# A change to a kernel

A Trainium2 kernel in Tile. Each change is traced through the code before it is run; then its result is given, and at the end why.

## The inputs

From the reference program:

~~~python
D_MODEL = 1024
BATCH = 1
SEQ = 256
DEPTH = 2
PLE_DIM = 256
HEAD_DIM = 64
DIFF_HEADS = 4
DSA_HEADS = 8
IDX_HEADS = 8
IDX_DIM = 64
TOPK_MAX = 256
N_GROUPS = 4
EXPERTS_PER_GROUP = 8
TOP_K_IN_GROUP = 2
D_EXPERT = 256
ROPE_THETA = 500000.0
ROT_DIM = HEAD_DIM // 4
Q_BLOCK = 128
LN_EPS = 1e-5
NEG_INF = -1e30
ALPHA = (2 * DEPTH) ** 0.25
BETA = (8 * DEPTH) ** -0.25
DIFF_WIDTH = DIFF_HEADS * 2 * HEAD_DIM
DSA_WIDTH = DSA_HEADS * HEAD_DIM
SPLIT_SIZES = (DIFF_WIDTH, DIFF_WIDTH, DIFF_WIDTH, DSA_WIDTH, DSA_WIDTH, DSA_WIDTH,
               IDX_HEADS * IDX_DIM, IDX_DIM, IDX_HEADS, D_MODEL, D_MODEL)
W_IN_COLS = sum(SPLIT_SIZES)
kernel_name = 'hybrid_diffattn_dsa_hiermoe_deepnorm'
_drawn_inputs = setup_inputs
def setup_inputs(seed: int = 0) -> dict:
    key = jax.random.key(seed)
    ks = jax.random.split(key, 24)
    L, D = DEPTH, D_MODEL
    G, E, F = N_GROUPS, EXPERTS_PER_GROUP, D_EXPERT
    nrm = lambda k, shape, scale: jax.random.normal(k, shape, jnp.float32) * scale
    return {
        'x': nrm(ks[0], (BATCH, SEQ, D), 1.0),
        'p': nrm(ks[1], (L, BATCH, SEQ, PLE_DIM), 1.0),
        'positions': jnp.broadcast_to(jnp.arange(SEQ, dtype=jnp.int32), (BATCH, SEQ)),
        'w_in': nrm(ks[2], (L, D, W_IN_COLS), D ** -0.5),
        'diff_lambda': nrm(ks[3], (L, 4, HEAD_DIM), 0.1),
        'diff_subln_g': 1.0 + nrm(ks[4], (L, 2 * HEAD_DIM), 0.01),
        'w_branch_diff': nrm(ks[5], (L, DIFF_WIDTH, D), DIFF_WIDTH ** -0.5),
        'w_branch_dsa': nrm(ks[6], (L, DSA_WIDTH, D), DSA_WIDTH ** -0.5),
        'w_out': nrm(ks[7], (L, D, D), BETA * D ** -0.5),
        'ln1_g': 1.0 + nrm(ks[8], (L, D), 0.01),
        'ln1_b': nrm(ks[9], (L, D), 0.01),
        'w_route_group': nrm(ks[10], (L, D, G), D ** -0.5),
        'b_route_group': nrm(ks[11], (L, G), 0.01),
        'w_route_expert': nrm(ks[12], (L, D, G * E), D ** -0.5),
        'b_route_expert': nrm(ks[13], (L, G * E), 0.01),
        'w_exp_gate': nrm(ks[14], (L, G, E, D, F), D ** -0.5),
        'w_exp_up': nrm(ks[15], (L, G, E, D, F), D ** -0.5),
        'w_exp_down': nrm(ks[16], (L, G, E, F, D), BETA * F ** -0.5),
        'w_ple': nrm(ks[17], (L, PLE_DIM, D), BETA * PLE_DIM ** -0.5),
        'w_ple_gate': nrm(ks[18], (L, D, D), D ** -0.5),
        'ln2_g': 1.0 + nrm(ks[19], (L, D), 0.01),
        'ln2_b': nrm(ks[20], (L, D), 0.01),
    }
def setup_inputs(seed=0):
    import zlib
    import numpy as np
    out = dict(_drawn_inputs(seed))
    spreads = {}
    factors = {'diff_lambda': 3.643,
     'diff_subln_g': 8.0,
     'ln1_g': 3.157,
     'ln1_b': 2.774,
     'b_route_group': 5.384,
     'b_route_expert': 6.103,
     'ln2_g': 3.479,
     'ln2_b': 3.238}
    for name, (base, spread) in spreads.items():
        noise = np.random.default_rng([zlib.crc32(name.encode()), seed]).standard_normal(out[name].shape)
        drawn = base * np.exp(spread * noise) if base else spread * noise
        out[name] = __import__('jax').numpy.asarray(drawn.astype(out[name].dtype))
    for name, factor in factors.items():
        out[name] = (out[name] * factor).astype(out[name].dtype)
    return out
~~~

## The kernel

This version passes the check below. Parts that the changes do not touch are left out, as marked.

~~~python
import math
from contextlib import ExitStack
import numpy as np
import concourse.bass as bass
import concourse.tile as tile
from concourse import mybir
from concourse.bass import ds
from concourse._compat import with_exitstack
F32 = mybir.dt.float32
F32R = mybir.dt.float32r
BF16 = mybir.dt.bfloat16
I32 = mybir.dt.int32
AF = mybir.ActivationFunctionType
OP = mybir.AluOpType
AX = mybir.AxisListType
PSUM = bass.MemoryType.PSUM
D = 1024
S = 256
DEPTH = 2
P = 128
KT = D // P
TT = S // P
HD = 64
ROT = 16
HALF = 8
THETA = 500000.0
TOPK = 64
NG, EPG = 4, 8
NE = NG * EPG
FE = 256
PLE = 256
EPS = 1e-5
NEG = -1e30
GONE = -3e38
TAKEN = -3.2e38
ALPHA = (2 * DEPTH) ** 0.25
FAR = 1000.0
NFIX = 6
NBIG = 12
SEC = ["iq", "sq", "sk", "sv", "dq", "dk", "dv", "ga0", "ga1", "gb0", "gb1"]
N_IN = 4 * len(SEC)
O_BR = N_IN
O_OUT = O_BR + 8
O_PLE = O_OUT + 8
O_PLG = O_PLE + 2
O_EXP = O_PLG + 8
N_SLOT = O_EXP + 6 * NE
class Arena:
    def __init__(self, n):
        self.n, self.clock, self.low = n, 0, n
        self.free_at = {b: b - n for b in range(n)}
    def take(self, load, young):
        assert self.free_at, "the arena is full"
        order = sorted(self.free_at, key=self.free_at.get)
        b = order[0] if load else order[max(0, len(order) - 1 - young)]
        del self.free_at[b]
        self.low = min(self.low, len(self.free_at))
        return b
    def give(self, b):
        self.clock += 1
        assert b not in self.free_at
        self.free_at[b] = self.clock
@with_exitstack
def tile_hybrid_trunk(ctx: ExitStack, tc: tile.TileContext, x_in, xT_in, pT_in, pos_in, ws, wik, wrt, lnv,
                      brt, lamv, sublnv, out, places=46, t2b=4, young=4, gsb=1, hTb=2, silb=2, nring=5, early=(4, 5, 6), nahead=4, apart=8, npre=36, wA=1, wB=1, wC=1, wD=1, wE=3, inorder=2, e0=3, e1=3,  nearly_=0, peng_=1, ifat=10, im=0, df=0, dh=15, nol=0, diag=1, rpool='0000', lastemb=1, lastat=6, pre_if=((0,4),(0,5)), engs=None, nemb=1, nwarm=9, nfine=2, nah=4, o1=False, o2=True, o3=True, o4=True, order2=True, pa=2, pb=7, f1=True):
    nc = tc.nc
    V, A, G = nc.vector, nc.scalar, nc.gpsimd
    class Tensor:
        last = None
        def matmul(self, *a, **k):
            self.last = nc.tensor.matmul(*a, **k)
        def transpose(self, *a, **k):
            self.last = nc.tensor.transpose(*a, **k)
    PE = Tensor()
    def behind(*instructions):
        c = ExitStack()
        for i in instructions:
            if i is not None:
                c.enter_context(tc.issue_after(i.ins))
        return c
    def in_turn():
        return tc.issue_after(PE.last.ins)
    cp = ctx.enter_context(tc.tile_pool(name="cp", bufs=1))
    wk = ctx.enter_context(tc.tile_pool(name="wk", bufs=2))
    ps = ctx.enter_context(tc.tile_pool(name="ps", bufs=4, space=PSUM))
    cnt = [0]
    def nm(s):
        cnt[0] += 1
        return f"{s}_{cnt[0]}"
    def acc():
        return ps.tile([P, 512], F32, tag="acc", bufs=4, name=nm("acc"))
    def bank():
        return ps.tile([P, 512], F32, tag="mm", bufs=4, name=nm("mm"))
    def wt(shape, dt, tag, bufs):
        return wk.tile(shape, dt, tag=tag, bufs=bufs, name=nm(tag))
    arena = Arena(places)
    class Held:
        def __init__(self, shape, dt=F32, load=False, place=None):
            self.b = arena.take(load, young) if place is None else place
            self.t = wk.tile([P, 1024], dt, tag=f"a{self.b}", bufs=1, name=nm("a"))
            if len(shape) == 2:
                names = "a b"
                self.v = self.t[:, :shape[0] * shape[1]].rearrange("p (a b) -> p a b", a=shape[0])
            else:
                self.v = self.t[:, :shape[0]]
        def free(self):
            arena.give(self.b)
    def free(*hs):
        for h in hs:
            h.free()
    def load(l, i, shape):
        r = Held(shape, load=True)
        nc.sync.dma_start(r.t, ws[l, i])
        return r
    class Split:
        def __init__(self, nb):
            self.hi = [Held([4, S], F32R) for _ in range(nb // 4)]
            self.lo = [Held([4, S], F32R) for _ in range(nb // 4)]
        def get(self, k, t):
            ts = slice(t * P, (t + 1) * P)
            return self.hi[k // 4].v[:, k % 4, ts], self.lo[k // 4].v[:, k % 4, ts]
        def put(self, q, t, src):
            ts = slice(t * P, (t + 1) * P)
            split(self.hi[q].v[:, :, ts], self.lo[q].v[:, :, ts], src)
        def free(self):
            free(*self.hi, *self.lo)
    def t2(shape, dt=F32):
        return wt(shape, dt, "t2", t2b)
    def bcast_load(src, offset, n, t):
        nc.sync.dma_start(t, bass.AP(tensor=src.tensor, offset=src.offset + offset, ap=[[0, P], [1, n]]))
    copied = [None, None]
    def split(hi, lo, src, eng=V):
        copied[0] = A.activation(hi, src, AF.Copy)
        copied[1] = eng.tensor_tensor(lo, src, hi, op=OP.subtract)
    if nwarm:
        z = t2([P, 512], BF16)
        V.memset(z, 0.0)
        b = bank()
        for _ in range(nwarm):
            PE.matmul(b, z[:, :P], z, start=True, stop=True)
        A.activation(wt([P, 1], F32, "one", 1), z[:, :1], AF.Sin)
    xT = Split(KT)
    ahead, ready = [], []
    nearly, peng = nearly_, peng_
    x0 = [Held([4, S]) for _ in range(2)]
    for k in range(0, KT, 2):
        w = Held([2, 512], load=True)
        ahead.append(w)
        step = 1 if k < nfine else 2
        for i in range(0, 2, step):
            c = slice(k % 4 + i, k % 4 + i + step)
# ... lines 152 to 157 left out
    identr = cp.tile([P, P], F32R, name="identr")
    ident = identr.bitcast(F32)
    identb = cp.tile([P, P], BF16, name="identb")
    trib = cp.tile([P, P], BF16, name="trib")
    onesb = cp.tile([P, P], BF16, name="onesb")
    cmb = cp.tile([P, P + S], BF16, name="cmb")
    iom = cp.tile([P, P], F32, name="iom")
    kbon = cp.tile([P, NE], F32, name="kbon")
    krank = cp.tile([P, NE], F32, name="krank")
    kid = cp.tile([P, 2], F32, name="kid")
    caps = cp.tile([1, NE], F32, name="caps")
    mhalf = cp.tile([P, 4], F32, name="mhalf")
    nlams = cp.tile([P, DEPTH], F32, name="nlams")
    cs = cp.tile([P, TT, HALF], F32, name="cs")
    sn = cp.tile([P, TT, HALF], F32, name="sn")
    def causal(t):
        return cmb[:, P * t:P * t + P * (t + 1)]
    def constants():
        posi = cp.tile([P, TT], I32, name="posi")
# ... lines 177 to 202 left out
        posf = cp.tile([P, TT], F32, name="posf")
# ... lines 204 to 217 left out
        PIF = 3.14159250259
# ... lines 219 to 226 left out
    def factors(lv):
        lp = t2([P, DEPTH, 2, HD])
        lvv = lv.v.rearrange("p (l a b d) -> p l a b d", l=DEPTH, a=2, b=2)
        le = wt([P, DEPTH, 2], F32, "le", 1)
        for l in range(DEPTH):
            V.tensor_tensor(lp[:, l], lvv[:, l, :, 0, :], lvv[:, l, :, 1, :], op=OP.mult)
        lv.free()
        V.tensor_reduce(le, lp, axis=AX.X, op=OP.add)
        A.activation(le, le, AF.Exp)
        V.tensor_tensor(nlams, le[:, :, 1], le[:, :, 0], op=OP.subtract)
        for l in range(DEPTH):
            V.tensor_scalar(nlams[:, l:l + 1], nlams[:, l:l + 1], -(0.8 - 0.6 * math.exp(-0.3 * l)), None, op0=OP.add)
    def mm3(o, xs, wh, wl, start, stop):
        PE.matmul(o, xs[0], wh, start=start, stop=False)
        PE.matmul(o, xs[0], wl, start=False, stop=False)
        PE.matmul(o, xs[1], wh, start=False, stop=stop)
    def parts(w, ring=None, eng=V, old=False):
        if ring:
            ring.append(ring.pop(0))
        r = Held([2, 512], F32R, load=old, place=ring[-1] if ring else None)
        split(r.v[:, 0, :], r.v[:, 1, :], w, eng)
        return r
    def proj(l, first, nk, xs, apart=0, ahead=(), ready=()):
        o = [acc() for _ in range(TT)]
        late = []
        def mm(t, kt, w):
            mm3(o[t], xs.get(kt, t), w.v[:, 0, :], w.v[:, 1, :], kt == 0, kt == nk - 1)
        for s in range(nk // 2):
# ... lines 255 to 270 left out
        for kt, w in late:
            mm(1, kt, w)
            w.free()
        return o
    def small_T(o, xs, kt, wh, wl):
        hi, lo = xs.hi[kt // 4].v[:, kt % 4, :], xs.lo[kt // 4].v[:, kt % 4, :]
        PE.matmul(o, wh, hi, start=kt == 0, stop=False)
        PE.matmul(o, wl, hi, start=False, stop=False)
        PE.matmul(o, wh, lo, start=False, stop=kt == KT - 1)
    def transpose4(src, xs, q, t):
        b = bank()
        for j in range(4):
            PE.transpose(b[:, j * P:(j + 1) * P], src[:, j * P:(j + 1) * P], ident)
        xs.put(q, t, b.rearrange("p (j q) -> p j q", j=4))
    def wide(i, l):
        r = Held([D])
        nc.sync.dma_start(r.v[0:1], lnv[l, i:i + 1])
        G.partition_broadcast(r.v, r.v[0:1])
        return r
    def halves(x):
        return [[x[t].v[:, h * 512:(h + 1) * 512] for h in range(2)] for t in range(TT)]
    class Norm:
        def __init__(self, z, y, g, b, done, resid=None):
            self.z, self.y, self.g, self.b, self.done, self.resid = z, y, g, b, done, resid
            self.st = wt([P, TT, 2, 6], F32, "st", 1)
            self.mv = wt([P, TT, 2], F32, "mv", 1)
            self.rs = wt([P, TT, 1], F32, "rs", 1)
        def stats(self, t):
            for h in range(2):
                if self.resid:
                    self.resid(t, h)
                V.bn_stats(self.st[:, t, h, :], self.z[t][h])
            V.bn_aggr(self.mv[:, t, :], self.st[:, t])
            V.tensor_scalar(self.rs[:, t], self.mv[:, t, 1:2], EPS, None, op0=OP.add)
            return G.tensor_tensor(self.rs[:, t], self.rs[:, t], mhalf[:, :1], op=OP.pow)
        def apply(self, t, ordered=False):
            i = None
            for h in range(2):
                c = slice(h * 512, (h + 1) * 512)
                y = self.y[t].v[:, c]
                with behind(i if ordered else None):
                    V.scalar_tensor_tensor(y, self.z[t][h], self.mv[:, t, 0:1], self.g[:, c], op0=OP.subtract, op1=OP.mult)
                i = V.scalar_tensor_tensor(y, y, self.rs[:, t], self.b[:, c], op0=OP.mult, op1=OP.add)
                self.done(t, h)
            return i
    def rope(q, nh, E):
        cb = cs[:, :, None, :].to_broadcast([P, TT, nh, HALF])
        sb = sn[:, :, None, :].to_broadcast([P, TT, nh, HALF])
        qa, qb = q[:, :, :, 0:HALF], q[:, :, :, HALF:ROT]
        r = t2([P, 4, TT, 8, HALF])
        E.tensor_tensor(r[:, 0, :, :nh], qa, cb, op=OP.mult)
        E.tensor_tensor(r[:, 1, :, :nh], qb, sb, op=OP.mult)
        E.tensor_tensor(r[:, 2, :, :nh], qb, cb, op=OP.mult)
        E.tensor_tensor(r[:, 3, :, :nh], qa, sb, op=OP.mult)
        E.tensor_tensor(qa, r[:, 0, :, :nh], r[:, 1, :, :nh], op=OP.subtract)
        E.tensor_tensor(qb, r[:, 2, :, :nh], r[:, 3, :, :nh], op=OP.add)
    def heads_T(o, scale, late=False):
        q, qT = Held([TT, 512]), Held([4, S])
        for t in range(TT):
            A.activation(q.v[:, t, :], o[t], AF.Copy)
        rope(q.v.rearrange("p t (h d) -> p t h d", d=HD), 8, V)
        def turned_():
            for t in range(TT):
                b = bank()
                for j in range(4):
                    PE.transpose(b[:, j * P:(j + 1) * P], q.v[:, t, j * P:(j + 1) * P], ident)
                A.activation(qT.v[:, :, t * P:(t + 1) * P], b.rearrange("p (j q) -> p j q", j=4), AF.Copy, scale=scale)
            q.free()
# ... lines 339 to 344 left out
    for l in range(DEPTH):
# ... lines 346 to 352 left out
        def index_key():
# ... lines 354 to 368 left out
            bv = b[:, :TT * 72].rearrange("p (t n) -> p t n", t=TT)
            A.activation(ik[:, :, 0, :], bv[:, :, :HD], AF.Copy)
            V.tensor_scalar(iw, bv[:, :, HD:], float(8 ** -0.5), None, op0=OP.mult)
            rope(ik[:, :, 0:1, :], 1, V)
            V.tensor_copy(ik[:, :, 1, :], ik[:, :, 0, :])
            b = bank()
            for t in range(TT):
                PE.transpose(b[:, t * P:(t + 1) * P], ik[:, t].rearrange("p a d -> p (a d)"), ident)
            A.activation(ikT, b[:, :S], AF.Copy)
        smask = wt([P, TT, S], BF16, "sil", silb)
        iw = wt([P, TT, 8], F32, "iw", 1)
        ikT = wt([P, S], F32, "hT", hTb)
        def index_mask(iq, t):
            nk = P * (t + 1)
            sc = t2([P, S])
            per = 512 // nk
            ts = slice(t * P, (t + 1) * P)
            first = True
            for h0 in range(0, 8, 2 * per):
                bb = [bank(), bank()]
                for i in range(per):
                    for s in range(2):
                        PE.matmul(bb[s][:, i * nk:(i + 1) * nk], iq.v[s * 64:(s + 1) * 64, h0 // 2 + i, ts],
                                  ikT[s * 64:(s + 1) * 64, :nk], start=True, stop=True)
                for s in range(2):
                    r = t2([P, 512])
                    A.activation(r, bb[s], AF.Relu, scale=float(HD ** -0.5))
                    for i in range(per):
                        h = h0 + 2 * i + s
                        V.scalar_tensor_tensor(sc[:, :nk], r[:, i * nk:(i + 1) * nk], iw[:, t, h:h + 1],
                                               causal(t) if first else sc[:, :nk], op0=OP.mult, op1=OP.add)
                        first = False
            m8 = wt([P, 8], F32, "m8", 2)
            for r in range(TOPK // 8):
# ... lines 403 to 406 left out
        def scores(qT, kT, t, j0, per, mask):
# ... lines 408 to 411 left out
            if n == nk:
                mk = mask[:, None, :].to_broadcast([P, per, nk])
                for s in range(2):
                    PE.matmul(bb[s].rearrange("p (a k) -> p a k", k=nk), identb, mk, start=True, stop=False)
            for i in range(per):
                for s in range(2):
                    PE.matmul(bb[s][:, i * nk:(i + 1) * nk], qT.v[s * 64:(s + 1) * 64, j0 + i, ts],
                              kT.v[s * 64:(s + 1) * 64, j0 + i, :nk], start=n < nk, stop=n == nk and i == per - 1)
                if n < nk:
                    for s in range(2):
                        PE.matmul(bb[s][:, (i + 1) * nk - n:(i + 1) * nk], identb, mask, start=False, stop=True)
            return bb
        def softmax_rows(b, per, nk, sums):
            mx = wt([P, 4], F32, "mx", 4)
            V.tensor_reduce(mx[:, :per], b.rearrange("p (a k) -> p a k", k=nk), axis=AX.X, op=OP.max, negate=True)
            e = t2([P, 512])
            for i in range(per):
                A.activation(e[:, i * nk:(i + 1) * nk], b[:, i * nk:(i + 1) * nk], AF.Exp, bias=mx[:, i:i + 1],
                             accum_out=sums[i])
            return e
        def keys_first(e, n):
            b = bank()
            for j in range(n):
                PE.transpose(b[:, j * P:(j + 1) * P], e[:, j * P:(j + 1) * P], ident)
            eT = t2([P, 512])
            A.activation(eT[:, :n * P], b[:, :n * P], AF.Copy)
            return eT
        def projected_values(o):
            r = Held([TT, 512])
            for t in range(TT):
                A.activation(r.v[:, t, :], o[t], AF.Copy)
            return r
        def sparse(sq, sk, sv, ybT, t):
            nk = P * (t + 1)
            per = 512 // nk
            sums = wt([P, 2, 4], F32, "sums", 2)
            yb = bank()
            for j0 in range(0, 4, per):
                bb = scores(sq, sk, t, j0, per, smask[:, t, :nk])
                eT = []
                for s in range(2):
                    e = softmax_rows(bb[s], per, nk, [sums[:, s, j0 + i:j0 + i + 1] for i in range(per)])
                    V.reciprocal(sums[:, s, j0:j0 + per], sums[:, s, j0:j0 + per])
                    for i in range(per):
                        c = slice(i * nk, (i + 1) * nk)
                        V.tensor_scalar(e[:, c], e[:, c], sums[:, s, j0 + i:j0 + i + 1], None, op0=OP.mult)
                    eT.append(keys_first(e, 4))
                for i in range(per):
                    for kb in range(t + 1):
                        c = (i * (t + 1) + kb) * P
                        for s in range(2):
                            h = 2 * (j0 + i) + s
                            PE.matmul(yb[s * HD:(s + 1) * HD, (j0 + i) * P:(j0 + i + 1) * P],
                                      sv.v[:, kb, h * HD:(h + 1) * HD], eT[s][:, c:c + P], start=kb == 0, stop=kb == t)
            ybT.put(0, t, yb.rearrange("p (j q) -> p j q", j=4))
        def diff(dq, dk, dv, yaT, t):
# ... lines 468 to 473 left out
            for j0 in range(0, 4, per):
                bb = scores(dq, dk, t, j0, per, causal(t)[:, t * P:] if diag else causal(t))
                e0 = softmax_rows(bb[0], per, nk, [s0[:, j0 + i:j0 + i + 1] for i in range(per)])
                e1 = softmax_rows(bb[1], per, nk, [s1[:, j0 + i:j0 + i + 1] for i in range(per)])
                js = slice(j0, j0 + per)
                V.reciprocal(cf[:, js], s1[:, js])
                V.scalar_tensor_tensor(cf[:, js], cf[:, js], nlam, s0[:, js], op0=OP.mult, op1=OP.mult)
                for i in range(per):
                    c = slice(i * nk, (i + 1) * nk)
                    V.scalar_tensor_tensor(e0[:, c], e1[:, c], cf[:, j0 + i:j0 + i + 1], e0[:, c], op0=OP.mult,
                                           op1=OP.add)
                eT = keys_first(e0, 4)
                for i in range(per):
                    h = j0 + i
                    for kb in range(t + 1):
                        c = (i * (t + 1) + kb) * P
                        PE.matmul(ya[:, h * P:(h + 1) * P], eT[:, c:c + P], dv.v[:, kb, h * P:(h + 1) * P],
                                  start=kb == 0, stop=kb == t)
            V.reciprocal(s0, s0)
            y = t2([P, 512])
            yv = y.rearrange("p (h d) -> p h d", d=P)
            V.tensor_tensor(yv, ya.rearrange("p (h d) -> p h d", d=P), s0[:, :, None].to_broadcast([P, 4, P]),
                            op=OP.mult)
            y2 = t2([P, 512])
            V.tensor_tensor(y2, y, y, op=OP.mult)
            ms = wt([P, 4], F32, "ms", 2)
# ... lines 500 to 505 left out
        def gate(h, i):
            g = Held([TT, 512])
            o = proj(l, 28 + 8 * i + 4 * h, KT, xT)
            for t in range(TT):
                A.activation(g.v[:, t, :], o[t], AF.Sigmoid)
            return g
        qs = float(HD ** -0.5)
        index_key()
        def then(o, *qs):
            for q in qs:
                if hasattr(q, "later"):
                    with in_turn():
                        q.later()
            return o
# ... lines 520 to 531 left out
        iq.free()
        dq = heads_T(proj(l, 16, KT, xT), qs, dh & 4)
        ybT = Split(4)
        if l == 0:
            with tc.issue_after(copied[0].ins):
                factors(lv)
        sparse(sq, sk, sv, ybT, 0)
        dk = heads_T(then(proj(l, 20, KT, xT), dq), 1.0, dh & 8)
        sparse(sq, sk, sv, ybT, 1)
        free(sq, sk, sv)
        dv = projected_values(then(proj(l, 24, KT, xT), dk))
        yaT = Split(4)
        sg = wt([P, P], F32, "sg", 1)
        bcast_load(sublnv, l * P, P, sg)
        V.tensor_scalar(sg, sg, 1.0 - (0.8 - 0.6 * math.exp(-0.3 * l)), None, op0=OP.mult)
        gates = [gate(0, 0)]
# ... lines 548 to 551 left out
        br = wt([P, 36], F32, "br", 1)
        bcast_load(brt, l * 36, 36, br)
        pT = wt([P, 2, S], F32, "pT", 1)
        nc.sync.dma_start(pT, pT_in[l])
        if l == 0:
            x = [Held([D], load=True) for _ in range(TT)]
            for t in range(TT):
                nc.sync.dma_start(x[t].v, x_in[:, t, :])
# ... lines 560 to 565 left out
        for h in range(2):
            o = proj(l, O_BR + 4 * h + 2, 4, ybT)
            ms = [t2([P, 512]) for _ in range(TT)]
            for t in range(TT):
                V.tensor_tensor(ms[t], o[t], gates[2 * h + 1].v[:, t, :], op=OP.mult)
            o = proj(l, O_BR + 4 * h, 4, yaT)
            for t in range(TT):
                m = t2([P, 512])
                V.tensor_tensor(m, o[t], gates[2 * h].v[:, t, :], op=OP.mult)
                V.tensor_tensor(m, m, ms[t], op=OP.add)
# ... lines 576 to 579 left out
        lng, lnb = wide(0, l), wide(1, l)
        wr36 = Held([KT, 36])
        nc.sync.dma_start(wr36.v, wrt[l])
        o = [None, None]
        for h in range(2):
            o[h] = proj(l, O_OUT + 4 * h, KT, mT, apart * h)
        mT.free()
        for b in ring:
            arena.give(b)
        one = wt([P, 1], F32, "one", 1)
        A.activation(one, gates[3].v[:, 1, 0:1], AF.Exp)
        free(*gates[2:])
        def add_mix(t, h):
            xv = x[t].v[:, h * 512:(h + 1) * 512]
            V.scalar_tensor_tensor(xv, xv, ALPHA, o[h][t], op0=OP.mult, op1=OP.add)
        wple = {}
        class Embed:
            def __init__(self, q):
                self.q = q
                self.w = [load(l, O_PLG + 2 * q + k4, [4, 256]) for k4 in range(2)]
                if q % 2 == 0:
                    wple[q // 2] = load(l, O_PLE + q // 2, [4, 256])
            def run(self, t):
                self.products(t)
                self.gate()
                self.add(t)
            def products(self, t, some=range(KT + 2)):
                q, ts = self.q, slice(t * P, (t + 1) * P)
                if 0 in some:
                    self.b = bank()
                b = self.b
                for k in some:
                    if k < KT:
                        PE.matmul(b[:, :256], xtT[k // 4].v[:, k % 4, ts], self.w[k // 4].v[:, k % 4, :], start=k == 0,
                                  stop=False)
                    else:
                        PE.matmul(b[:, 256:], pT[:, k - KT, ts], wple[q // 2].v[:, 2 * (q % 2) + k - KT, :], start=False,
                                  stop=k == KT + 1)
            def gate(self):
                b = self.b
                g = wt([P, 256], F32, "sil", silb)
                A.activation(g, b[:, :256], AF.Sigmoid)
                V.tensor_tensor(g, g, b[:, 256:], op=OP.mult)
                e = t2([P, 2, 256], F32R)
                split(e[:, 0, :], e[:, 1, :], g)
                self.e = e
            def add(self, t):
                q, e = self.q, self.e
                yq = ya[t][q // 2][:, (q % 2) * 256:(q % 2 + 1) * 256]
                for i in range(2):
                    PE.matmul(yq, identr, e[:, i, :], start=False, stop=False)
                if t == TT - 1:
                    free(*self.w)
                    if q % 2:
                        wple[q // 2].free()
        xtT = [Held([4, S]) for _ in range(2)]
        logits = bank()
        ya = [[acc() for _ in range(2)] for _ in range(TT)]
        alphai = wt([P, 2 * P], F32, "hT", hTb)[:, :P]
        V.tensor_scalar(alphai, ident, ALPHA, None, op0=OP.mult)
        emb = {0: Embed(0)}
        def turn(t, h):
            b = bank()
            for j in range(4):
                PE.transpose(b[:, j * P:(j + 1) * P], x[t].v[:, h * 512 + j * P:h * 512 + (j + 1) * P], ident)
            A.activation(xtT[h].v[:, :, t * P:(t + 1) * P], b.rearrange("p (j q) -> p j q", j=4), AF.Copy)
        def route(t, some=range(KT)):
            for k in some:
                PE.matmul(logits[:, t * 36:(t + 1) * 36], xtT[k // 4].v[:, k % 4, t * P:(t + 1) * P], wr36.v[:, k, :],
                          start=k == 0, stop=k == KT - 1)
        def residual(t, h):
            PE.matmul(ya[t][h], alphai, x[t].v[:, h * 512:(h + 1) * 512], start=True, stop=False)
        def normed(t, h):
            if t == 0:
                turn(t, h)
            elif h == 0:
                for f in (lambda: residual(0, 0), lambda: route(0), lambda: emb[0].products(0, range(0, wA)),
                          lambda: turn(1, 0)):
                    with in_turn():
                        f()
            else:
                for f in (lambda: emb[0].products(0, range(wA, wB)), lambda: turn(1, 1), lambda: route(1, range(4)),
                          lambda: emb[0].products(0, range(wB, wC)), lambda: route(1, range(4, KT)),
                          lambda: residual(0, 1), lambda: residual(1, 0), lambda: residual(1, 1)):
                    with in_turn():
                        f()
                if wD > wC:
                    with in_turn():
                        emb[0].products(0, range(wC, wD))
        norm = Norm(halves(x), x, lng.v, lnb.v, normed, add_mix)
        for t in range(TT):
            norm.stats(t)
            norm.apply(t, o1 and t == 1)
        free(lng, lnb, wr36)
        lv = logits[:, :TT * 36].rearrange("p (t n) -> p t n", t=TT)
        g8 = wt([P, TT, 8], F32, "g8", 1)
        gm = wt([P, TT, 8], F32, "gm", 1)
        gt = wt([P, TT, 8], F32, "e8", 1)
        gx = wt([P, TT, NG], F32, "gx", 1)
        em = wt([P, TT, 8], F32, "em", 1)
# ... lines 680 to 710 left out
        cw = wt([P, TT, NE], F32, "cw", 1)
        posm = wt([P, TT, NE], F32, "posm", 1)
        def places_of(b, mask, cols):
            n = cols.stop - cols.start
            PE.matmul(b[:, 0:n], trib, mask[:, 0, :], start=True, stop=True)
            PE.matmul(b[:, n:2 * n], onesb, mask[:, 0, :], start=True, stop=False)
            PE.matmul(b[:, n:2 * n], trib, mask[:, 1, :], start=False, stop=True)
            V.scalar_tensor_tensor(posm[:, :, cols], mask, -FAR, b[:, :2 * n].rearrange("p (t e) -> p t e", t=TT),
                                   op0=OP.mult, op1=OP.add)
        groups = [(r, 2) for r in range(0, NFIX, 2)] + [(r, 4) for r in range(NBIG, NE, 4)] + \
            [(r, 2) for r in range(NFIX, NBIG, 2)]
        def gather(gs, xg, halves=(0, 1)):
            for k4 in halves:
                b = bank()
                for k in range(4):
                    ks = slice((4 * k4 + k) * P, (4 * k4 + k + 1) * P)
                    for t in range(TT):
                        PE.matmul(b[:, k * P:(k + 1) * P], x[t].v[:, ks], gs[:, t, :], start=t == 0, stop=t == TT - 1)
                A.activation(xg.v[:, 4 * k4:4 * k4 + 4, :], b.rearrange("p (k s) -> p k s", k=4), AF.Copy)
        def ways(gs, weights, sT):
            n = weights.shape[-1]
            b = bank()
            for t in range(TT):
                PE.transpose(b[:, t * P:(t + 1) * P], gs[:, t, :], ident)
            for t in range(TT):
                PE.matmul(b[:, 2 * P:2 * P + n], gs[:, t, :], weights[:, t, :], start=t == 0, stop=t == TT - 1)
            V.tensor_copy(sT, b[:, :2 * P].rearrange("p (t q) -> p t q", t=TT))
            return b[:, 2 * P:2 * P + n]
        marked = [None]
        def marks_of(gi):
            r0, n = groups[gi]
            w = P // n
            gs = wt([P, TT, P], F32, "gs", gsb)
            marked[0] = V.tensor_tensor(gs.rearrange("p t (e s) -> p t e s", e=n),
                            iom[:, None, None, :w].to_broadcast([P, TT, n, w]),
                            posm[:, :, r0:r0 + n, None].to_broadcast([P, TT, n, w]), op=OP.is_equal)
            return gs
        def ways_of(gi, gs):
            r0, n = groups[gi]
            w = P // n
            sT = wt([P, TT, P], F32R, "sT", 2)
            bw = ways(gs, cw[:, :, r0:r0 + n], sT)
            wsl = wt([P, 1], F32, "wsl", 3)
            for i in range(n):
                V.tensor_copy(wsl[i * w:(i + 1) * w], bw[i * w:(i + 1) * w, i:i + 1])
            return sT, wsl
        def slots_of(gi):
            gs, xg = marks_of(gi), Held([KT, P])
            gather(gs, xg)
            return xg, *ways_of(gi, gs)
        b = bank()
        places = bank()
        with in_turn():
            for t in range(TT):
                PE.matmul(b[:NE, 0:NE], onesb[:, :NE], mkf[:, t, :], start=t == 0, stop=t == TT - 1)
            for t in range(TT):
                PE.matmul(b[:NE, NE:NE + 2], mkf[:, t, :], onesb[:, :2], start=t == 0, stop=t == TT - 1)
        with in_turn():
            places_of(places, mkf[:, :, :NFIX], slice(0, NFIX))
        gs = marks_of(0)
        with tc.issue_after(marked[0].ins):
            e8 = wt([P, TT, 8], F32, "e8", 1)
            V.tensor_scalar(mxr[:, 2, :], m8[:, :, 0], -1.0, None, op0=OP.mult)
            for t in range(TT):
                A.activation(e8[:, t, :], el[:, t, :], AF.Exp, bias=mxr[:, 2, t:t + 1])
            w8 = wt([P, TT, EPG], F32, "w8", 1)
            V.tensor_tensor(w8, e8, two, op=OP.mult)
            V.tensor_reduce(mxr[:, 3, :], w8, axis=AX.X, op=OP.add)
            V.tensor_tensor(mxr[:, 3, :], mxr[:, 3, :], mxr[:, 1, :], op=OP.mult)
            V.reciprocal(mxr[:, 3, :], mxr[:, 3, :])
            comb = wt([P, TT, NG, EPG], F32, "el4", 1)
            for t in range(TT):
                V.scalar_tensor_tensor(comb[:, t], w8[:, t, None, :].to_broadcast([P, NG, EPG]), mxr[:, 3, t:t + 1],
                                       ohb[:, t], op0=OP.mult, op1=OP.mult)
            cbf = comb.rearrange("p t g e -> p t (g e)")
            first = Held([KT, P])
            key = wt([NE, NE], F32, "key", 1)
            V.scalar_tensor_tensor(key, b[:NE, 0:NE], float(NE), kbon[:NE], op0=OP.mult, op1=OP.add)
            kcol = wt([NE, 3], F32, "kcol", 1)
            V.tensor_copy(kcol[:, 0:1], b[:NE, NE:NE + 1])
            V.scalar_tensor_tensor(kcol[:, 1:2], kcol[:, 0:1], float(NE), kid[:NE, 1:2], op0=OP.mult, op1=OP.add)
            V.tensor_scalar(key, key, kcol[:, 1:2], None, op0=OP.is_gt)
            V.tensor_reduce(kcol[:, 2:3], key, axis=AX.X, op=OP.add)
            perm = wt([NE, NE], F32, "key", 1)
            V.tensor_scalar(perm, krank[:NE], kcol[:, 2:3], None, op0=OP.is_equal)
            V.tensor_copy(cw[:, :, :NFIX], cbf[:, :, :NFIX])
        with in_turn():
            emb[0].products(0, range(wD, wE))
        with in_turn():
            gather(gs, first, (0,))
        b = bank()
        with in_turn():
            PE.matmul(b[0:1, 2 * NE:3 * NE], kid[:NE, 0:1], perm, start=True, stop=True)
            PE.matmul(b[0:1, 3 * NE:4 * NE], kcol[:, 0:1], perm, start=True, stop=True)
        ids = wt([1, NE], I32, "ids", 1)
        V.tensor_copy(ids, b[0:1, 2 * NE:3 * NE])
        over = wt([NE, NE], F32, "over", 1)[0:1]
        V.tensor_tensor(over, b[0:1, 3 * NE:4 * NE], caps, op=OP.subtract)
        with in_turn():
            b2 = bank()
            for t in range(TT):
                PE.transpose(b2[:NE, t * P:(t + 1) * P], cbf[:, t, :], ident)
            combT = wt([P, S], F32, "hT", hTb)[:NE]
            A.activation(combT, b2[:NE, :S], AF.Copy)
        cmx = wt([1, 1], F32, "cmx", 1)
        V.tensor_reduce(cmx, over, axis=AX.X, op=OP.max)
# ... lines 817 to 820 left out
        def between():
            with in_turn():
                gather(gs, first, (1,))
            with in_turn():
                for t in range(TT):
                    PE.matmul(b[:, t * NE:(t + 1) * NE], combT[:, t * P:(t + 1) * P], perm, start=True, stop=True)
            with in_turn():
                r = ways_of(0, gs)
            ranked = wt([P, TT, NG, EPG], F32, "el4", 1).rearrange("p t g e -> p t (g e)")
            V.tensor_copy(ranked, b[:, :2 * NE].rearrange("p (t e) -> p t e", t=TT))
# ... lines 831 to 834 left out
        def fetch(gi, j):
            r0, n = groups[gi]
            if r0 >= NFIX and gi not in ranks:
                ranks[gi] = [nc.sync.value_load(ids[0:1, r0 + i:r0 + i + 1], min_val=0, max_val=NE - 1)
                             for i in range(n)]
            fetched[gi, j] = [Held([2, 512], load=True) for _ in range(n)]
            for i in range(n):
                if r0 < NFIX:
                    src = ws[l, O_EXP + 6 * (r0 + i) + j]
                else:
                    src = ws[l, ds(O_EXP + 6 * ranks[gi][i] + j, 1)].rearrange("o p n -> (o p) n")
                nc.sync.dma_start(fetched[gi, j][i].t, src)
        def weights_of(gi, js):
            for j in js:
                if (gi, j) not in fetched:
                    fetch(gi, j)
            return [fetched.pop((gi, j)) for j in js]
        def hidden_act(gu, wsl, sil):
            A.activation(sil, gu[:, :FE], AF.Sigmoid)
            V.scalar_tensor_tensor(sil, sil, wsl, gu[:, :FE], op0=OP.mult, op1=OP.mult)
            V.tensor_tensor(sil, sil, gu[:, FE:], op=OP.mult)
            return sil
        def turned(sil):
            b = bank()
            for f in range(2):
                PE.transpose(b[:, f * P:(f + 1) * P], sil[:, f * P:(f + 1) * P], ident)
            hT = wt([P, 2 * P], F32, "hT", hTb).rearrange("p (f s) -> p f s", f=2)
            A.activation(hT, b[:, :2 * P].rearrange("p (f s) -> p f s", f=2), AF.Copy)
            return hT
        def halves_of(yp):
            y = t2([P, 512], F32R), t2([P, 512], F32R)
            split(*y, yp)
            return y
        def combine(y, sT, h, t, stop=False):
            PE.matmul(ya[t][h], sT[:, t, :], y[0], start=False, stop=False)
            PE.matmul(ya[t][h], sT[:, t, :], y[1], start=False, stop=stop)
        def rest(r, start, chunks):
            er = nc.sync.value_load(ids[0:1, ds(r, 1)], min_val=0, max_val=NE - 1)
            def weights(j):
                w = Held([2, 512])
                nc.sync.dma_start(w.t, ws[l, ds(O_EXP + 6 * er + j, 1)].rearrange("o p n -> (o p) n"))
                return w
            pe_ = wt([P, TT, 1], F32, "pe", 1)
            V.tensor_copy(pe_, posm[:, :, ds(r, 1)])
            ce = wt([P, TT, 1], F32, "ce", 1)
            V.tensor_copy(ce, cw[:, :, ds(r, 1)])
            for c in range(chunks):
                g1 = wt([P, TT, P], F32, "gs", gsb)
                for t in range(TT):
                    V.tensor_scalar(g1[:, t, :], iom, float(start + P * c), pe_[:, t, :], op0=OP.add, op1=OP.is_equal)
                xg = Held([KT, P])
                gather(g1, xg)
                sT = t2([P, TT, P], F32R)
                bw = ways(g1, ce, sT)
                wsl = wt([P, 1], F32, "wsl", 3)
                V.tensor_copy(wsl, bw)
                gu = bank()
                for j in range(4):
                    w = weights(j)
                    for k in range(2):
                        kt = 2 * j + k
                        PE.matmul(gu, xg.v[:, kt, :], w.v[:, k, :], start=kt == 0, stop=kt == KT - 1)
                    w.free()
                xg.free()
                hT = turned(hidden_act(gu, wsl, t2([P, FE])))
                yp = [bank() for _ in range(2)]
                for f in range(2):
                    w = weights(4 + f)
                    for h in range(2):
                        PE.matmul(yp[h], hT[:, f, :], w.v[:, h, :], start=f == 0, stop=f == 1)
                    w.free()
                for h in range(2):
                    y = halves_of(yp[h])
                    for t in range(TT):
                        combine(y, sT, h, t)
        for i in range(npre // 2):
            fetch(i // 6, i % 6)
        for q in range(1, 1 + nemb):
            emb[q] = Embed(q)
        def front(gi, xg, sT, wsl, between=None):
            r0, n = groups[gi]
            w = P // n
            sl = [slice(i * w, (i + 1) * w) for i in range(n)]
            wr = weights_of(gi, range(4))
            gu = bank()
            for kt in range(KT):
                for i in range(n):
                    PE.matmul(gu[sl[i], :], xg.v[:, kt, sl[i]],
                              wr[kt // 2][i].v[:, kt % 2, :], start=kt == 0, stop=kt == KT - 1)
                if kt % 2:
                    free(*wr[kt // 2])
                if kt == KT // 2 - 1 and between:
                    sT, wsl = between()
            xg.free()
            return hidden_act(gu, wsl, wt([P, FE], F32, "sil", silb)), sT
        def back(gi, sil, sT):
            ysplit.clear()
            ysplits.clear()
            r0, n = groups[gi]
            w = P // n
            sl = [slice(i * w, (i + 1) * w) for i in range(n)]
            wr = weights_of(gi, range(4, 6))
            if gi == last and l < DEPTH - 1:
                ahead.extend(load(l + 1, i, [2, 512]) for i in range(len(ahead), KT // 2))
                ready.extend(parts(r.v[:, k, :], eng=G) for r in ahead[:nearly] for k in range(2))
            hT = turned(sil)
            ys = []
            for h in range(2):
                yp = bank()
                for f in range(2):
                    for i in range(n):
                        PE.matmul(yp[sl[i], :], hT[:, f, sl[i]], wr[f][i].v[:, h, :], start=f == 0, stop=f == 1)
                y = halves_of(yp)
                ysplits.append(copied[0])
# ... lines 949 to 957 left out
        with in_turn():
            held = front(0, first, None, None, between)
        others = bank()
        with in_turn():
            places_of(others, mks[:, :, NFIX:], slice(NFIX, NE))
        for gi in range(len(groups)):
            if gi == e1:
                emb[0].products(0, range(wE, KT + 2))
                emb[0].gate()
                emb[0].add(0)
            if gi == e0:
                emb[0].run(1)
            if gi in early:
                q = 1 + early.index(gi)
                if q not in emb:
                    emb[q] = Embed(q)
                emb[q].run(0)
                if q < 3:
                    emb[q].run(1)
            if gi == ifat:
                for i, j in pre_if:
                    fetch(gi + i, j)
                if l < DEPTH - 1:
                    ahead.extend(load(l + 1, i, [2, 512]) for i in range(nah))
                most = nc.values_load(cmi[0:1, 0:1], min_val=0, max_val=S)
                with tc.If(most > 0):
                    with tc.For_i(0, NBIG, 1) as r:
                        rest(r, 64, 2)
                    with tc.For_i(NBIG, NE, 1) as r:
                        rest(r, 32, 1)
            after = front(gi + 1, *slots_of(gi + 1)) if gi + 1 < len(groups) else None
            if gi == lastat and (l == DEPTH - 1 or lastemb == 2):
                emb[3].run(1)
# ... lines 991 to 998 left out
        def finish(t, h):
            c = slice(h * 512, (h + 1) * 512)
            if l < DEPTH - 1:
                transpose4(xn[t].v[:, c], xT, h, t)
            else:
                nc.sync.dma_start(out[:, t, c], xn[t].v[:, c])
# ... lines 1005 to 1038 left out
    def rows(w):
        return w.reshape(-1, 2, P, w.shape[-1]).transpose(0, 2, 1, 3).reshape(-1, P, 1024)
# ... lines 1041 to 1052 left out
        gu = e[:, :4].reshape(NE, 4, P, 2, 2, FE)
# ... lines 1054 to 1071 left out
def kernel(**inputs):
# ... lines 1073 to 1078 left out
    args = [nc.dram_tensor(n, a.shape, _mybir.dt.from_np(a.dtype), kind="ExternalInput").ap() for n, a in arrays.items()]
    o = nc.dram_tensor("out", (P, TT, D), _mybir.dt.float32, kind="ExternalOutput").ap()
# ... lines 1081 to 1086 left out
~~~

## The check

Each version is built for the chip and then run in the instruction-level simulator with its race detector on. The run must end, and the outputs must be finite and agree with the reference within bounds. A version can fail by a data race, a semaphore race, a deadlock, NaN or inf, wrong values, a read of memory that it has not written, or a refusal by the build. The simulator fills memory that was never written with NaN and refuses most reads of bytes that still belong to an earlier tile. Tile gives a tile its slot at its first write; tiles of one tag take their slots in the order in which the code first writes them, while other ready work may be reordered; a deadlock over slots is found when the kernel is built.

## Change 1, to the kernel above

~~~diff
--- before.py
+++ after.py
@@ -62,7 +62,7 @@
         self.free_at[b] = self.clock
 @with_exitstack
 def tile_hybrid_trunk(ctx: ExitStack, tc: tile.TileContext, x_in, xT_in, pT_in, pos_in, ws, wik, wrt, lnv,
-                      brt, lamv, sublnv, out, places=46, t2b=4, young=4, gsb=1, hTb=2, silb=2, nring=5, early=(4, 5, 6), nahead=4, apart=8, npre=36, wA=1, wB=1, wC=1, wD=1, wE=3, inorder=2, e0=3, e1=3,  nearly_=0, peng_=1, ifat=10, im=0, df=0, dh=15, nol=0, diag=1, rpool='0000', lastemb=1, lastat=6, pre_if=((0,4),(0,5)), engs=None, nemb=1, nwarm=9, nfine=2, nah=4, o1=False, o2=True, o3=True, o4=True, order2=True, pa=2, pb=7, f1=True):
+                      brt, lamv, sublnv, out, places=46, t2b=4, et=1, rt='sil', young=4, gsb=1, hTb=2, silb=2, nring=5, early=(4, 5, 6), nahead=4, apart=8, npre=36, wA=1, wB=1, wC=1, wD=1, wE=3, inorder=2, e0=3, e1=3,  nearly_=0, peng_=1, ifat=10, im=0, df=0, dh=15, nol=0, diag=1, rpool='0000', lastemb=1, lastat=6, pre_if=((0,4),(0,5)), engs=None, nemb=1, nwarm=9, nfine=2, nah=4, o1=False, o2=True, o3=True, o4=True, order2=True, pa=2, pb=7, f1=True):
     nc = tc.nc
     V, A, G = nc.vector, nc.scalar, nc.gpsimd
     class Tensor:
@@ -433,7 +433,7 @@
             b = bank()
             for j in range(n):
                 PE.transpose(b[:, j * P:(j + 1) * P], e[:, j * P:(j + 1) * P], ident)
-            eT = t2([P, 512])
+            eT = wt([P, 512], F32, "pT", 1) if et else t2([P, 512])
             A.activation(eT[:, :n * P], b[:, :n * P], AF.Copy)
             return eT
         def projected_values(o):
@@ -896,7 +896,7 @@
                         PE.matmul(gu, xg.v[:, kt, :], w.v[:, k, :], start=kt == 0, stop=kt == KT - 1)
                     w.free()
                 xg.free()
-                hT = turned(hidden_act(gu, wsl, t2([P, FE])))
+                hT = turned(hidden_act(gu, wsl, wt([P, FE], F32, rt, silb)))
                 yp = [bank() for _ in range(2)]
                 for f in range(2):
                     w = weights(4 + f)
~~~

### Trace

1. The diff, hunk by hunk.
 - Signature: adds `et=1` and `rt='sil'`. Both are defaults, so both take effect unless the call in the left-out part of `kernel` overrides them.
 - `keys_first`: `eT` moves from tag `t2` (`t2b=4` slots) to tag `pT` with 1 slot, shared with `pT = wt([P, 2, S], F32, "pT", 1)`.
 - `rest`: the activation buffer `[P, FE]` moves from `t2` to tag `sil`, `silb=2` slots, shared with `smask`, `Embed.gate` and `front`.

2. Shapes and space. `eT` is 512 × 4 = 2048 bytes per partition, and `pT` is 2 × 256 × 4 = 2048 bytes. The `sil` users are `smask` at 2 × 256 × 2 = 1024 bytes and `[P, FE]` F32 at 1024 bytes. No tag grows, so space closes.

3. Operand legality. `A.activation(eT[:, :n * P], b[:, :n * P], AF.Copy)` still reads PSUM and writes F32 SBUF. With `n=4` it writes all 512 columns before any matmul reads them, so no unwritten bytes are read. `hidden_act` writes `sil` by a Sigmoid before the two vector operations read it. Both close here.

4. The `rest` slots. At `gi == ifat`, the result `held` of an earlier `front` may still occupy one of the two `sil` slots. Can the loop run on the other? Each chunk makes one `sil`, whose last reader is the pair of transposes in `turned`, and the next chunk's tile needs only that release. `Embed.gate` ends its use at `split(e[:, 0, :], e[:, 1, :], g)`, which waits for nothing from the loop. One slot is enough, provided one `sil` is pending; where `held` is consumed falls in lines 991 to 998, left out. No failure is shown here.

5. `eT` in `diff`. One `eT = keys_first(e0, 4)` per `j0`, read by matmuls into `ya` before the next trip's tile. Each waits for its predecessor's matmuls, which need nothing later. This closes for the printed lines. Where `diff` is called relative to the load `nc.sync.dma_start(pT, pT_in[l])` is left out, and no finding rests on it.

6. `eT` in `sparse`, t=0. `nk=128`, `per=4`, one trip with `j0=0`. The `for s in range(2)` loop runs `eT.append(keys_first(e, 4))` twice before any matmul on `yb`. Call the tiles E0 and E1. E0 takes the only `pT` slot at its activation. E1's activation needs the same slot, so it must wait until every reader of E0 has finished.

7. Who reads E0? The loops are `i` in 0..3, `kb=0`, `s` in 0..1. The matmul order is E0(i=0), E1(i=0), E0(i=1), E1(i=1), E0(i=2), E1(i=2), E0(i=3), E1(i=3). E0's last reader, at i=3, stands behind three readers of E1.

8. Can the E0 readers be pulled ahead of the E1 readers? They write `yb[0:64, ...]` and `yb[64:128, ...]`, different partitions of one PSUM tile and one bank. Bank-level tracking of a PSUM tile keeps two TensorE instructions on the same bank in queue order, without a semaphore. Then E0(i=1) is ordered after E1(i=0). The Trainium skill states that MATMULs start and complete in program order and that only LDWEIGHTS is pulled ahead, so the hardware cannot undo that order.

9. The cycle: E1(i=0) waits for E1's activation; the activation waits for the release of E0's slot; the release waits for E0(i=3); E0(i=3) is behind E1(i=0). The old `t2` tag gave E0 and E1 separate slots, so it had no such wait. The new slot count lies below the number of tiles live together.

10. The t=1 call, as a middle case. `nk=256`, `per=2`, and for `j0=0` the order is E0, E1 for (i,kb) = (0,0), (0,1), (1,0), (1,1). E0's fourth reader follows three readers of E1, which gives the same cycle. `j0=2` repeats it, and so does layer 1.

11. Could it instead be stale data? Tile gives a slot only after release, so E1 cannot overwrite E0 early. The fault is a wait without end, not a race or wrong values. The one escape is a scheduler that places all four E0 matmuls before any E1 matmul, which needs no order edge between same-bank matmuls on disjoint partitions.

12. Weighing: the `sil` move closes on the lines shown. The `pT` move puts two simultaneously live tiles of `sparse` into one slot, with interleaved readers. The first `sparse(sq, sk, sv, ybT, 0)` of layer 0 should meet the cycle while the kernel is built. The forecast is a slot deadlock, with the reordering in step 11 as the remaining chance of a pass.

Verdict before the run: it deadlocks (chance of passing: 22 in 100).

### Result

The version deadlocked.

~~~text
DeadlockException: Deadlock detected!
Tile gm_1336_6482 (needed by I-6488, InstMemset from kernel.py::682) is waiting for a slot of tag 'gm' of pool 'wk' (bufs=1); all of that tag's slots are held by gm_414_2169.
Tile g8_1335_6481 (needed by I-6487, InstMemset from kernel.py::681) is waiting for a slot of tag 'g8' of pool 'wk' (bufs=1); all of that tag's slots are held by g8_413_2168.
Tile em_1339_6485 (needed by I-6489, InstMemset from kernel.py::683) is waiting for a slot of tag 'em' of pool 'wk' (bufs=1); all of that tag's slots are held by em_417_2172.
Tile pT_148_864 (needed by I-865, InstActivation from kernel.py::437) is waiting for a slot of tag 'pT' of pool 'wk' (bufs=1); all of that tag's slots are held by pT_144_845.
Tile a_362_1908 (needed by I-1909, InstDMACopy from kernel.py::287) is waiting for a slot of tag 'a31' of pool 'wk' (bufs=1); all of that tag's slots are held by a_355_1868.
Tile a_363_1911 (needed by I-1912, InstDMACopy from kernel.py::287) is waiting for a slot of tag 'a37' of pool 'wk' (bufs=1); all of that tag's slots are held by a_352_1848.
Tile a_364_1914 (needed by I-1915, InstDMACopy from kernel.py::582) is waiting for a slot of tag 'a29' of pool 'wk' (bufs=1); all of that tag's slots are held by a_345_1822.
Tile a_403_2093 (needed by I-2094, InstDMACopy from kernel.py::113) is waiting for a slot of tag 'a14' of pool 'wk' (bufs=1); all of that tag's slots are held by a_131_793.
Tile a_448_2272 (needed by I-2274, InstDMACopy from kernel.py::846) is waiting for a slot of tag 'a15' of pool 'wk' (bufs=1); all of that tag's slots are held by a_291_1547.
Tile a_449_2273 (needed by I-2275, InstDMACopy from kernel.py::846) is waiting for a slot of tag 'a16' of pool 'wk' (bufs=1); all of that tag's slots are held by a_294_1567.
Tile a_450_2276 (needed by I-2278, InstDMACopy from kernel.py::846) is waiting for a slot of tag 'a41' of pool 'wk' (bufs=1); all of that tag's slots are held by a_4_78.
[cut]
~~~

## Trying a fix

Steps 6 to 9 found this: `pT_148_864`, needed by the activation I-865 at line 437, waits for the only `pT` slot, held by `pT_144_845`. The repair must finish the first tile's matmuls before the second is written; a second slot would cost 2048 bytes.

~~~diff
--- before.py
+++ after.py
@@ -449,5 +449,4 @@
             for j0 in range(0, 4, per):
                 bb = scores(sq, sk, t, j0, per, smask[:, t, :nk])
-                eT = []
                 for s in range(2):
                     e = softmax_rows(bb[s], per, nk, [sums[:, s, j0 + i:j0 + i + 1] for i in range(per)])
@@ -456,12 +455,11 @@
                         c = slice(i * nk, (i + 1) * nk)
                         V.tensor_scalar(e[:, c], e[:, c], sums[:, s, j0 + i:j0 + i + 1], None, op0=OP.mult)
-                    eT.append(keys_first(e, 4))
-                for i in range(per):
-                    for kb in range(t + 1):
-                        c = (i * (t + 1) + kb) * P
-                        for s in range(2):
-                            h = 2 * (j0 + i) + s
+                    eT = keys_first(e, 4)
+                    for i in range(per):
+                        h = 2 * (j0 + i) + s
+                        for kb in range(t + 1):
+                            c = (i * (t + 1) + kb) * P
                             PE.matmul(yb[s * HD:(s + 1) * HD, (j0 + i) * P:(j0 + i + 1) * P],
-                                      sv.v[:, kb, h * HD:(h + 1) * HD], eT[s][:, c:c + P], start=kb == 0, stop=kb == t)
+                                      sv.v[:, kb, h * HD:(h + 1) * HD], eT[:, c:c + P], start=kb == 0, stop=kb == t)
             ybT.put(0, t, yb.rearrange("p (j q) -> p j q", j=4))
         def diff(dq, dk, dv, yaT, t):
~~~

Each `eT` of `sparse` now has all its readers in the code before the next `keys_first`, so one slot suffices. The two values of `s` write separate 64-partition halves of `yb`, and each column block still finishes its group before the next starts. No space is added. The remaining risk is a `diff` call in left-out lines after the `pT` load, which would hold the slot, or trouble with `sil` in `rest`; both look less likely than a pass. Chance of passing: 82 in 100.

The patched version deadlocked.

~~~text
DeadlockException: Deadlock detected!
Tile a_1137_5499 (needed by I-5500, InstDMACopy from kernel.py::113) is waiting for a slot of tag 'a36' of pool 'wk' (bufs=1); all of that tag's slots are held by a_280_1500.
Tile a_1140_5519 (needed by I-5520, InstDMACopy from kernel.py::113) is waiting for a slot of tag 'a10' of pool 'wk' (bufs=1); all of that tag's slots are held by a_281_1501.
Tile sil_869_4171 (needed by I-4095, BassTileConditionalBlock from kernel.py::981) is waiting for a slot of tag 'sil' of pool 'wk' (bufs=2); only 1 of that tag's slots is held (by sil_826_4010), but this control-flow block can't start until as many are free as its body uses.
Tile a_1030_4961 (needed by I-4962, InstDMACopy from kernel.py::113) is waiting for a slot of tag 'a29' of pool 'wk' (bufs=1); all of that tag's slots are held by a_847_4065.
[cut]
~~~

### A second try, on top of the first

The run shows that the first fault is gone: no `pT` line is printed, though the message is cut. Another fault that it hid now shows. I-4095, the conditional block at line 981, needs `sil_869_4171`. Only `sil_826_4010` of two `sil` slots is held, but the block cannot start until as many are free as its body uses. Its first loop runs `rest(r, 64, 2)` and its second `rest(r, 32, 1)`, so their chunks make three such tiles, for which the two slots are not both free. At `gi == ifat` the activation buffer from `front(10)` was made one trip earlier and is likely read by `back` after the block in left-out lines, so it keeps one slot. Step 4 counted only one slot for the loop. The set-off is `wt([P, FE], F32, rt, silb)` in `rest`. The repair can take that buffer off `sil`; `t2` already served it.

~~~diff
--- before.py
+++ after.py
@@ -895,5 +895,5 @@
                     w.free()
                 xg.free()
-                hT = turned(hidden_act(gu, wsl, wt([P, FE], F32, rt, silb)))
+                hT = turned(hidden_act(gu, wsl, t2([P, FE])))
                 yp = [bank() for _ in range(2)]
                 for f in range(2):
~~~

The block then asks for no `sil` slot, and its use of the four `t2` slots is what the passing kernel had. The `pT` move, the main part of the change, stays, so `t2` has fewer users than before; `rt` is left as an unused default. No tag grows. The printed `a` waits look like consequences of the blocked section. What remains is a further fault in the cut part of the message or a wrong order exposed in layer 1. Chance of passing: 88 in 100.

The patched version passed the check.

The run confirms that both waits are gone; it was not run on a chip. The patch cures them with no added edge, but in `sparse` the second `eT` now waits for the first one's matmuls, and the `sil` move is given up, which leaves `rt` unused. That `back` reads the held `sil` after the block is a guess at left-out lines. The second patch was tested only with the first in place.

## Why change 1 failed

First fault: tiles that must be live together need as many slots as there are of them. This comes from the loops of `sparse` and the one-slot tag. Before the change `t2b=4` protected these lines: both `eT` fitted beside the two `e` tiles, whatever the order of the matmuls. That queue order kept the matmuls interleaved is likely, since no message names them.

Second fault, hidden by the first: a conditional block whose body makes at least as many tiles of a tag as the tag has slots cannot start while a tile that it does not use holds one of them, even if the body could run its chunks one after another through one slot. The rule is printed in the message of the second run. A tile held across the block takes one of the two `sil` slots away. Before the change the body took its buffer from `t2` and asked for no `sil` slot.

On a chip. The build stops while the instructions are being ordered, so no program exists and nothing reaches a chip.

On a chip. The build stops while the instructions are being ordered, so no program exists and nothing reaches a chip.

The trace in hindsight. The forecast was right about the deadlock. Steps 6 to 9 decided it and hold: `eT.append(keys_first(e, 4))` runs twice before the `yb` matmuls. The message fits the t=0 call, as step 12 expected.

Step 8 rested on how the builder orders same-bank matmuls on disjoint partitions. The result shows that the escape of step 11 was not taken, not why.

Step 4 took one free `sil` slot as enough for the loop. The run of the first patch shows that it is not, because the block asks for its slots before it starts; the `sil` move was a second deadlock. Step 12, which says that the `sil` move closes on the lines shown, is false for the same reason. The `diff` question of step 5 is settled as far as the build goes: the patched version keeps `eT` on the one `pT` slot and passes.

To carry over. When a tile moves to a tag with fewer slots, count how many of that tag's tiles are made before the first one's last reader. If interleaved readers need both tiles and their order is kept, as for matmuls into one bank of a PSUM tile, one slot cannot serve them. Inside a conditional block, count all the slots that its body uses, and add the tiles of that tag held across it.
